# Late weight preparation reorganised around a deferred save list, with a longer initial wait in the query/key weight preparation

A Trainium2 kernel in Tile, reviewed for correctness before it was run.

## The reference

~~~python
import math
import jax, jax.numpy as jnp
from jax import lax
import numpy as np
D_MODEL = 1024
BATCH = 1
SEQ = 1024
DEPTH = 2
N_MIXERS = 2
N_A_LAYERS = (DEPTH + 1) // 2
N_B_LAYERS = DEPTH // 2
CHUNK = 128
GATE_WIDTH = D_MODEL
GATE_GROUPS = 8
GATE_GROUP_DIM = GATE_WIDTH // GATE_GROUPS
WINDOW_DILATIONS = ((128, 1), (512, 4), (2048, 16))
N_DIL_GROUPS = len(WINDOW_DILATIONS)
ATT_HEADS = 8
HEAD_DIM = 64
ATT_WIDTH = ATT_HEADS * HEAD_DIM
N_BUCKETS = 32
MAX_EXACT = N_BUCKETS // 2
REL_MAX_DISTANCE = max(w for w, _ in WINDOW_DILATIONS)
D_FF = 4 * D_MODEL
EPS = 1e-6
NEG_INF = -1e30
kernel_name = "interleaved_gmlp_dilated_attention_trunk"
def _rms_norm(x, g):
    xf = x.astype(jnp.float32)
    y = xf * lax.rsqrt(jnp.mean(xf * xf, axis=-1, keepdims=True) + EPS)
    return (y * g.astype(jnp.float32)).astype(x.dtype)
def _layer_norm(x, g, b):
    xf = x.astype(jnp.float32)
    mu = jnp.mean(xf, axis=-1, keepdims=True)
    xc = xf - mu
    y = xc * lax.rsqrt(jnp.mean(xc * xc, axis=-1, keepdims=True) + EPS)
    return (y * g.astype(jnp.float32) + b.astype(jnp.float32)).astype(x.dtype)
def _t5_bucket(distance):
    small = distance < MAX_EXACT
    nf = jnp.maximum(distance, 1).astype(jnp.float32)
    large = MAX_EXACT + (jnp.log(nf / MAX_EXACT) / math.log(REL_MAX_DISTANCE / MAX_EXACT)
                         * (N_BUCKETS - MAX_EXACT)).astype(jnp.int32)
    large = jnp.minimum(large, N_BUCKETS - 1)
    return jnp.where(small, distance, large)
def _chunk_gating_mixer(h, w_in, ln_g, ln_b, w_s, b_s, w_out):
    B_, S_, _ = h.shape
    uv = jax.nn.gelu(h @ w_in, approximate=False)
    u, v = jnp.split(uv, 2, axis=-1)
    v = _layer_norm(v, ln_g, ln_b)
    nc = S_ // CHUNK
    v = v.reshape(B_, nc, CHUNK, GATE_GROUPS, GATE_GROUP_DIM)
    causal = jnp.tril(jnp.ones((CHUNK, CHUNK), dtype=bool))
    w = jnp.where(causal[None], w_s, 0.0)
    mixed = jnp.einsum('gts,bnsgc->bntgc', w, v) + b_s.T[None, None, :, :, None]
    gate = mixed.reshape(B_, S_, GATE_WIDTH)
    return (u * gate) @ w_out
def _dilated_group(q, k, v, bias_table, window, dilation):
    B_, S_, H, hd = q.shape
    blk = window // dilation
    span = blk * dilation
    Sp = -(-S_ // span) * span
    nb = Sp // span
    def split(t):
        t = jnp.pad(t, ((0, 0), (0, Sp - S_), (0, 0), (0, 0)))
        return t.reshape(B_, nb, blk, dilation, H, hd)
    def with_prev(t):
        prev = jnp.pad(t, ((0, 0), (1, 0), (0, 0), (0, 0), (0, 0), (0, 0)))[:, :-1]
        return jnp.concatenate([prev, t], axis=2)
    qb = split(q)
    kc = with_prev(split(k))
    vc = with_prev(split(v))
    s = jnp.einsum('bnqrhc,bnkrhc->bnrhqk', qb, kc) * (HEAD_DIM ** -0.5)
    rel = blk + jnp.arange(blk)[:, None] - jnp.arange(2 * blk)[None, :]
    band = (rel >= 0) & (rel <= blk)
    bucket = _t5_bucket(jnp.clip(rel, 0, blk) * dilation)
    bias = jnp.transpose(bias_table[bucket], (2, 0, 1))
    first = (jnp.arange(nb)[:, None, None] == 0) & (jnp.arange(2 * blk)[None, None, :] < blk)
    valid = band[None] & ~first
    logits = jnp.where(valid[None, :, None, None], s + bias[None, None, None], NEG_INF)
    m = jnp.max(logits, axis=-1)
    p = jnp.exp(logits - m[..., None])
    den = jnp.sum(p, axis=-1)
    num = jnp.einsum('bnrhqk,bnkrhc->bnqrhc', p, vc)
    num = num.reshape(B_, Sp, H, hd)[:, :S_]
    den = jnp.transpose(den, (0, 1, 4, 2, 3)).reshape(B_, Sp, H)[:, :S_]
    m = jnp.transpose(m, (0, 1, 4, 2, 3)).reshape(B_, Sp, H)[:, :S_]
    return num, den, m
def _dilated_attention_mixer(h, w_qkv, w_out, rel_bias):
    B_, S_, _ = h.shape
    qkv = (h @ w_qkv).astype(jnp.float32).reshape(B_, S_, 3, N_DIL_GROUPS, ATT_HEADS, HEAD_DIM)
    rb = rel_bias.astype(jnp.float32)
    nums, dens, maxs = [], [], []
    for g, (window, dil) in enumerate(WINDOW_DILATIONS):
        n_, d_, m_ = _dilated_group(qkv[:, :, 0, g], qkv[:, :, 1, g], qkv[:, :, 2, g],
                                    rb[:, g * ATT_HEADS:(g + 1) * ATT_HEADS], window, dil)
        nums.append(n_)
        dens.append(d_)
        maxs.append(m_)
    m_all = jnp.max(jnp.stack(maxs), axis=0)
    scales = [jnp.exp(m_ - m_all) for m_ in maxs]
    num_sum = sum(n_ * c[..., None] for n_, c in zip(nums, scales))
    den_sum = sum(d_ * c for d_, c in zip(dens, scales))
    o = (num_sum / den_sum[..., None]).astype(h.dtype).reshape(B_, S_, ATT_WIDTH)
    return o @ w_out
def setup_inputs(seed: int = 0) -> dict:
    key = jax.random.key(seed)
    ks = jax.random.split(key, 16)
    f32 = jnp.float32
    nrm = lambda k, shape, s: jax.random.normal(k, shape, f32) * s
    qkv_cols = 3 * N_DIL_GROUPS * ATT_HEADS * HEAD_DIM
    return {
        "x": jax.random.normal(ks[0], (BATCH, SEQ, D_MODEL), f32),
        "mix_norm_g": 1.0 + nrm(ks[1], (DEPTH, D_MODEL), 0.05),
        "mlp_norm_g": 1.0 + nrm(ks[2], (DEPTH, D_MODEL), 0.05),
        "final_norm_g": 1.0 + nrm(ks[3], (D_MODEL,), 0.05),
        "a_w_in": nrm(ks[4], (N_A_LAYERS, D_MODEL, 2 * GATE_WIDTH), D_MODEL ** -0.5),
        "a_ln_g": 1.0 + nrm(ks[5], (N_A_LAYERS, GATE_WIDTH), 0.05),
        "a_ln_b": nrm(ks[6], (N_A_LAYERS, GATE_WIDTH), 0.02),
        "a_w_s": nrm(ks[7], (N_A_LAYERS, GATE_GROUPS, CHUNK, CHUNK), CHUNK ** -0.5),
        "a_b_s": 1.0 + nrm(ks[8], (N_A_LAYERS, GATE_GROUPS, CHUNK), 0.1),
        "a_w_out": nrm(ks[9], (N_A_LAYERS, GATE_WIDTH, D_MODEL), GATE_WIDTH ** -0.5),
        "b_w_qkv": nrm(ks[10], (N_B_LAYERS, D_MODEL, qkv_cols), D_MODEL ** -0.5),
        "b_w_out": nrm(ks[11], (N_B_LAYERS, ATT_WIDTH, D_MODEL), ATT_WIDTH ** -0.5),
        "rel_bias": nrm(ks[12], (N_BUCKETS, N_DIL_GROUPS * ATT_HEADS), 0.5),
        "w_up": nrm(ks[13], (DEPTH, D_MODEL, D_FF), D_MODEL ** -0.5),
        "w_down": nrm(ks[14], (DEPTH, D_FF, D_MODEL), D_FF ** -0.5),
    }
def reference(x, mix_norm_g, mlp_norm_g, final_norm_g, a_w_in, a_ln_g, a_ln_b, a_w_s, a_b_s,
              a_w_out, b_w_qkv, b_w_out, rel_bias, w_up, w_down):
    h = x
    for layer in range(DEPTH):
        y = _rms_norm(h, mix_norm_g[layer])
        j = layer // N_MIXERS
        if layer % N_MIXERS == 0:
            y = _chunk_gating_mixer(y, a_w_in[j], a_ln_g[j], a_ln_b[j], a_w_s[j], a_b_s[j], a_w_out[j])
        else:
            y = _dilated_attention_mixer(y, b_w_qkv[j], b_w_out[j], rel_bias)
        h = h + y
        y = _rms_norm(h, mlp_norm_g[layer])
        h = h + jnp.square(jax.nn.relu(y @ w_up[layer])) @ w_down[layer]
    return _rms_norm(h, final_norm_g)
_drawn_inputs = setup_inputs
def setup_inputs(seed=0):
    import zlib
    import numpy as np
    out = dict(_drawn_inputs(seed))
    spreads = {}
    factors = {'a_ln_g': 2.7, 'a_ln_b': 6.621}
    for name, (base, spread) in spreads.items():
        noise = np.random.default_rng([zlib.crc32(name.encode()), seed]).standard_normal(out[name].shape)
        drawn = base * np.exp(spread * noise) if base else spread * noise
        out[name] = __import__('jax').numpy.asarray(drawn.astype(out[name].dtype))
    for name, factor in factors.items():
        out[name] = (out[name] * factor).astype(out[name].dtype)
    return out
~~~

## The kernel before

This version passed the check below.

Parts that the change does not touch are left out, as marked.

~~~python
from contextlib import ExitStack, nullcontext
import numpy as np
import concourse.bass as bass
import concourse.tile as tile
from concourse import mybir
from concourse._compat import with_exitstack
from concourse.masks import make_identity
F32 = mybir.dt.float32
F32R = mybir.dt.float32r
AF = mybir.ActivationFunctionType
ALU = mybir.AluOpType
PSUM = bass.MemoryType.PSUM
DRAM = bass.MemoryType.DRAM
P = 128
D = 1024
S = 1024
HALF = 512
KT = D // P
EPS = 1e-6
NEG = 1e30
BIG = 3.0e38
DIL = (1, 4, 16)
VEC = 384
# ... lines 24 to 30 left out
class Flow:
# ... lines 32 to 37 left out
    def ready(self, s):
        ev, at = s[1]
        if ev is None:
            return at
        return None if ev.t is None else ev.t + at
    def step(self, s):
        try:
# ... lines 45 to 48 left out
    def pump(self):
        while True:
            for s in self.side:
                at = self.ready(s)
                if at is not None and at <= self.t:
                    self.step(s)
                    break
# ... lines 56 to 60 left out
    def until(self, there):
        while not there():
            at = [a for a in (self.ready(s) for s in self.side) if a is not None]
            self.t = max(self.t, min(at))
            self.pump()
    def drain(self):
        while self.side:
            at = [a for a in (self.ready(s) for s in self.side) if a is not None]
            self.t = max(self.t, min(at))
            self.pump()
ORDER = (1, 2, 0)
COL = 0.422
TRANSPOSE = 115.0
PRIO = 60
WARM = 11
MMB = 3
OPEN = 5
WHOLE = 6
FIRST = 6
LATER = (2, 4, 6)
CALM = (1600.0, 1600.0, 1200.0, 1600.0)
PREPARED = ((1, 2, 3, 4, 5), (6, 7, 8, 10), (9, 11))
PACE = (2100.0, 2500.0, 1900.0, 3500.0)
LAT = dict(sum=2600.0, rms=2600.0, tile=1600.0, gate=8500.0, soft=5500.0, turn=4200.0, fe=1300.0, v=2000.0, qk=4200.0, merge=2600.0, out=700.0, fex=3.0, ve=1600.0, vd=6000.0, ex=15000.0)
@with_exitstack
def trunk(ctx: ExitStack, tc: tile.TileContext, xT, w_u, w_v, w_o, w_s, b_s, w_qkv, w_vt, w_bo, rel,
# ... lines 87 to 89 left out
    const = ctx.enter_context(tc.tile_pool(name="const", bufs=1))
    slots = ctx.enter_context(tc.tile_pool(name="slots", bufs=37))
    wpool = ctx.enter_context(tc.tile_pool(name="wpool", bufs=8))
    tpool = ctx.enter_context(tc.tile_pool(name="tpool", bufs=13))
    small = ctx.enter_context(tc.tile_pool(name="small", bufs=3))
    psm = ctx.enter_context(tc.tile_pool(name="psm", bufs=MMB, space=PSUM))
    psa = ctx.enter_context(tc.tile_pool(name="psa", bufs=8 - MMB, space=PSUM))
    dram = ctx.enter_context(tc.tile_pool(name="dram", bufs=2, space=DRAM))
    ctx.enter_context(tc.manual_schedule(engines={mybir.EngineType.PE}))
    def temp():
        return tpool.tile([P, HALF], F32, tag="t", name="t")
    def spare():
        return tpool.tile([P, HALF], F32, tag="b", name="b", bufs=2)
    def rtemp():
        return tpool.tile([P, HALF], F32R, tag="t", name="tr")
    def slot(shape=(P, S), dtype=F32, name="s"):
        return slots.tile(list(shape), dtype, tag="s", name=name)
# ... lines 107 to 118 left out
    def wpair(name="wp"):
        return Pair(wpool.tile([P, 2, HALF], F32R, tag="w", name=name))
    def raw():
        return tpool.tile([P, HALF], F32, tag="r", name="r", bufs=4)
    def load(src, t=None):
        src, n = src if isinstance(src, list) else [src], 0
        t = raw() if t is None else t
        for x in src:
            nc.sync.dma_start(t[:, n:n + x.shape[1]], x)
            n += x.shape[1]
        return t[:, 0:n]
    def mm_bank():
        return psm.tile([P, HALF], F32, tag="mm", name="mm")
    def at_bank():
        return psa.tile([P, HALF], F32, tag="at", name="at")
    def matmul(out, lhsT, rhs, passes=1, **kw):
        nc.tensor.matmul(out, lhsT, rhs, **kw)
        n = 1
        for d in rhs.shape[1:]:
            n *= d
        flow.pe(max(n, 64) * COL * passes)
    def transpose(out, src):
        nc.tensor.transpose(out, src, ident)
        flow.pe(TRANSPOSE)
    vec = const.tile([P, 7, KT], F32, name="vec")
    nc.scalar.dma_start(vec, vecs)
    ident = const.tile([P, P], F32, name="ident")
    make_identity(nc, ident)
    ones = const.tile([P, P], F32, name="ones")
    nc.vector.memset(ones, 1.0)
    scalars = small.tile([P, 2], F32, name="scalars", bufs=1)
# ... lines 150 to 153 left out
    idle = psa.tile([P, HALF], F32, tag="at", name="idle")
# ... lines 155 to 159 left out
    def weight(src, own=None):
        lo = wpool.tile([P, D], F32R, tag="w", name="wlo")
        hi = wpool.tile([P, D], F32R, tag="w", name="whi")
        for i in range(2):
            split(hi[:, half(i)], lo[:, half(i)], load(src[:, half(i)], own and own()))
        return hi, lo
    def mm(bank, w, cols, x, ks=None):
        hi, lo = w
        n = len(cols)
        for k in range(n) if ks is None else ks:
            c = cols[k]
            flow.until(lambda: len(x) > k)
            matmul(bank, hi[:, c], x[k][0], start=(k == 0), stop=False)
            matmul(bank, hi[:, c], x[k][1], start=False, stop=False)
            matmul(bank, lo[:, c], x[k][0], start=False, stop=(k == n - 1))
            flow.pump()
    KCOLS = [blk(k) for k in range(KT)]
    roots = []
    def rsqrt(src, scale, out=None):
        n = src.shape[1]
        sd = small.tile([P, n], F32, tag="sd", name="sd")
        roots.append(nc.scalar.activation(sd, src, AF.Sqrt, bias=eps, scale=scale).ins)
        v = small.tile([P, n], F32, tag="rv", name="rv")
        nc.vector.tensor_scalar(v, src, scale, EPS, op0=ALU.mult, op1=ALU.add)
        r = small.tile([P, n], F32, tag="rr", name="rr")
        nc.vector.reciprocal(r, sd)
        a = small.tile([P, n], F32, tag="ra", name="ra")
        nc.vector.tensor_tensor(a, r, v, op=ALU.mult)
        nc.vector.scalar_tensor_tensor(a, a, -0.5, r, op0=ALU.mult, op1=ALU.mult)
        q = small.tile([P, n], F32, tag="rq", name="rq") if out is None else out
        nc.vector.scalar_tensor_tensor(q, a, 1.5, r, op0=ALU.add, op1=ALU.mult)
        return q
    class Square:
# ... lines 193 to 195 left out
        def add(self, k):
# ... lines 197 to 201 left out
            elif k < KT - 1:
                nc.gpsimd.tensor_tensor(self.acc, self.acc, sq, op=ALU.add)
            elif self.n < HALF or len(self.first) > 1:
                self.parts.append(sq)
            else:
                nc.vector.tensor_tensor(self.acc, self.acc, sq, op=ALU.add)
        def rms(self, out=None):
            ps = at_bank()
            nb = self.n // P
            for b in range(nb):
                for i, x in enumerate(self.parts):
                    matmul(ps[:, b:b + 1], x[:, blk(b)], ones[:, 0:1], passes=2, start=(i == 0),
                           stop=(i == len(self.parts) - 1))
            with tc.high_priority(offset=PRIO):
                return rsqrt(ps[:, 0:nb], 1.0 / D, out)
# ... lines 217 to 244 left out
    SEVEN = (1, 5, 7, 6, 2, 3, 4)
    def three(bank, w, c, x, start, stop, own=slice(0, HALF), **kw):
        matmul(bank, w.hi[:, c], x.hi[:, own], start=start, stop=False, **kw)
        matmul(bank, w.hi[:, c], x.lo[:, own], start=False, stop=False, **kw)
        matmul(bank, w.lo[:, c], x.hi[:, own], start=False, stop=stop, **kw)
    def product(bank, w, xs, more=False):
        for k, x in enumerate(xs):
            three(bank, w, blk(k), x, not more and k == 0, k == len(xs) - 1, skip_group_check=True)
            flow.pump()
    class Weights:
        def __init__(self, src, own=None, place=None, order=(5, 6, 2, 7, 3)):
            self.own, self.place, self.order = own or raw, place or wpair, order
            self.w = {}
            self.r = {ij: load(src(*ij), self.own()) for ij in ((1, 0), (1, 1), (0, 0), (0, 1))}
        def __getitem__(self, p):
            return self.w[p]
# ... lines 261 to 280 left out
    def plain(layer, q):
        w = {}
        for j in range(2):
            for i in range(2):
                w[i, j] = wpair().split(load(w_up[layer, q, i, j]))
        return w
    class Terms:
# ... lines 288 to 306 left out
        def second(self, sq, gi):
# ... lines 308 to 311 left out
            for k in range(4):
                yield self.there[k], 0
                y, x, (y0, y1) = [], [], (self.kept[k][:, j, :] for j in range(2))
                for j in range(2):
                    o = 4 * j + k
                    t = raw()
                    nc.vector.scalar_tensor_tensor(t, h[o][:, sq.cols], vec[:, gi, o:o + 1], pb, op0=ALU.mult, op1=ALU.mult)
                    y.append(t)
# ... lines 320 to 323 left out
                nc.gpsimd.tensor_tensor(y0, y[1], y[0], op=ALU.subtract)
                nc.gpsimd.tensor_tensor(y1, y1, t2, op=ALU.subtract)
                yield 2 * LAT["tile"]
                for j in range(2):
                    self.blocks[j, 1].append(x[j])
                self.t[5].append(pair("t1").split(t1))
                self.t[6].append(pair("t2").split(t2))
        def second_plain(self, sq, gi):
            r = sq.rms()
            yield LAT["rms"]
            pb = spread(r)
            self.more = [slot((P, 2, HALF), F32, "keep") for _ in range(4)]
            for k in range(4):
                for j in range(2):
                    o, y = 4 * j + k, self.more[k][:, j, :]
                    nc.vector.scalar_tensor_tensor(y, h[o][:, sq.cols], vec[:, gi, o:o + 1], pb, op0=ALU.mult, op1=ALU.mult)
                    x = pair().split(y)
                    yield LAT["tile"]
                    self.blocks[j, 1].append(x)
        def differences(self, pace):
            tt = nc.vector.tensor_tensor
            for k in range(4):
                yield self.there[k], 0
                (y00, y10), (y01, y11) = ((t[k][:, 0, :], t[k][:, 1, :]) for t in (self.kept, self.more))
                for p, out, a, b in ((5, y00, y01, y00), (7, y01, y11, y01), (6, y11, y11, y00), (4, y10, y10, y11)):
                    tt(out, a, b, op=ALU.subtract)
                    self.t[p].append(pair(f"t{p}").split(out))
                    yield pace
        def rest(self, n=3):
            for k, x in enumerate(self.kept):
                self.t[7].append(pair("t3").split(x[:, 0, :]))
                if k < n:
                    self.t[4].append(pair("t4").split(x[:, 1, :]))
        def last(self):
            t4 = temp()
            nc.gpsimd.tensor_copy(t4, self.kept[3][:, 1, :])
            return lambda: self.t[4].append(pair("t4").split(t4))
    def start_terms(sq, s, gi, terms):
        flow.add((terms.second if s else terms.first)(sq, gi), LAT["sum"])
    wd = {(i, p): dram.tile([P, 2, HALF], F32, name=f"wd{i}_{p}", bufs=1) for i in sum(PREPARED, ()) for p in SEVEN}
    def prepare(unit_list, pace, own=temp):
        tt = nc.vector.tensor_tensor
        for i in unit_list:
            n = 3 * (i // 3 * 3 + ORDER[i % 3])
            r00, r10, r01, r11 = (load(w_qkv[n + a][:, half(b)], own()) for a, b in ((0, 0), (1, 0), (0, 1), (1, 1)))
            yield max(pace, 8000.0) if own is raw else pace
            def put(p, src):
                hi, lo = rtemp(), rtemp()
                split(hi, lo, src)
                for e, t in enumerate((hi, lo)):
                    nc.sync.dma_start(wd[i, p][:, e, :], t.bitcast(F32))
            put(1, r00)
            tt(r10, r10, r11, op=ALU.add)
            tt(r00, r10, r00, op=ALU.subtract)
            yield pace
            put(6, r00)
            yield pace
            put(5, r10)
            tt(r10, r11, r00, op=ALU.subtract)
            yield pace
            put(2, r01)
            tt(r01, r01, r00, op=ALU.subtract)
            yield pace
            for p, src in ((7, r10), (3, r01), (4, r11)):
                put(p, src)
                yield pace
    LATE = {("dl", 0, a): w_dl[0, a] for a in range(4)}
    LATE.update({("up", q, i, j): (w_up[1, q, i, j]) for q in range(2) for j in range(2) for i in range(2)})
    LATE.update({("bo", hp, b): w_bo[hp][:, half(b)] for hp in range(4) for b in range(2)})
    LATE.update({("vt", k): w_vt[0, k] for k in range(KT)})
    LATE.update({("dl", 1, a): w_dl[1, a] for a in range(4)})
    wl = {key: dram.tile([P, 2, HALF], F32, name="wl" + "_".join(map(str, key)), bufs=1) for key in LATE}
    def prepare_late():
        def fetch(src):
            r = rtemp()
            return r, load(src, r.bitcast(F32))
        keys = list(LATE)
        held = fetch(LATE[keys[0]])
        yield
        for n, key in enumerate(keys):
            lo, r = held
            if n + 1 < len(keys):
                held = fetch(LATE[keys[n + 1]])
            hi = rtemp()
            split(hi, lo, r)
            for e, t in enumerate((hi, lo)):
                nc.sync.dma_start(wl[key][:, e, :], t.bitcast(F32))
            yield
    coming_late = prepare_late()
    def late(*key, place=None):
        w = (place or wpair)()
        nc.sync.dma_start(w.t.bitcast(F32), wl[key])
        return w
    vg = {}
    wsh = slot((P, 8, P), F32R, "wsh")
    wsl = slot((P, 8, P), F32R, "wsl")
    rb = slot((P, 8, P), F32, "rb")
    rsb = slot(name="rsb")
    rs = const.tile([P, 8], F32, name="rs")
    ys = [[], []]
    sq = [Square(half(0)), Square(half(1))]
    def load_x(s, k):
        nc.sync.dma_start(h[k][:, half(s)], xT[k * P:(k + 1) * P, half(s)])
    def scaled(s, k):
        x, g = h[k][:, half(s)], vec[:, 0, k:k + 1]
        hi, lo = pair().both()
        if (s, k) == (0, 0):
            nc.vector.tensor_scalar(hi, x, g, None, op0=ALU.mult)
        else:
            nc.scalar.activation(hi, x, AF.Copy, scale=g)
        nc.vector.scalar_tensor_tensor(lo, x, g, hi.bitcast(F32), op0=ALU.mult, op1=ALU.subtract)
        ys[s].append((hi, lo))
        sq[s].add(k)
    def spread_rms(s):
        pb = spread(rs[:, 4 * s:4 * s + 4])
        nc.scalar.activation(rsb[:, half(s)], pb, AF.Copy)
        yield 0
    gate_raw = []
    def gate_loads():
        for i in range(2):
            w3 = spare().rearrange("p (g t) -> p g t", g=4)
            nc.scalar.dma_start(w3, w_s[:, 4 * i:4 * i + 4, :])
            gate_raw.append(w3)
        nc.scalar.dma_start(rb.rearrange("p m t -> p (m t)"), b_s.partition_broadcast(P))
    def gate_weights():
        one = rtemp()[:, 0:P]
        nc.scalar.activation(one, ones, AF.Copy)
        for i, w3 in enumerate(gate_raw):
            nc.gpsimd.affine_select(w3, w3, pattern=[[0, 4], [1, P]], compare_op=ALU.is_ge, fill=0.0,
                                    base=0, channel_multiplier=-1)
            split(wsh[:, 4 * i:4 * i + 4, :], wsl[:, 4 * i:4 * i + 4, :], w3)
        yield 6000
        for i in range(2):
            ps = at_bank()
            for e, w in enumerate((wsh, wsl)):
                matmul(ps, one, w[:, 4 * i:4 * i + 4, :], start=e == 0, stop=e == 1)
            for g in range(4):
# ... lines 461 to 466 left out
    def spatial():
        for n in range(8):
            yield v_done[n], 600
            v = vg[n]
            st = small.tile([P, 2, 6], F32, tag="bn", name="bn")
            for i in range(2):
                nc.vector.bn_stats(st[:, i, :], v[:, i * HALF:(i + 1) * HALF])
            mv = small.tile([P, 2], F32, tag="mv", name="mv")
# ... lines 475 to 477 left out
            for i in range(2):
                t, hi, lo = temp(), rtemp(), rtemp()
                c = slice(i * HALF, (i + 1) * HALF)
                nc.vector.tensor_scalar(t, v[:, c], mv[:, 0:1], r, op0=ALU.subtract, op1=ALU.mult)
# ... lines 482 to 499 left out
    def v_out(banks, chunks):
        for n in chunks:
# ... lines 502 to 507 left out
            v_done[n].t = v_done[n].t or flow.t
    for gi, chunks in enumerate(((0, 1, 2), (3, 4, 5), (6, 7))):
        banks = {}
        for k in range(KT):
# ... lines 512 to 532 left out
            if k == 0:
                for i, n in enumerate(chunks):
                    for f in range(2):
                        banks[n, f] = mm_bank() if 2 * i + f >= 6 - MMB else at_bank()
            order = [(e, i, n, f) for i, n in enumerate(chunks) for f in range(2) for e in range(3)]
            if gi == 0 and k == 0:
                order.sort(key=lambda t: (t[0], t[3]))
            for e, i, n, f in order:
                x, c = ys[n // 4][k], blk(n % 4)
# ... lines 542 to 567 left out
    for tiles in ((0, 1, 2), (3,), (4,), (5, 6, 7)):
# ... lines 569 to 571 left out
        for s in range(2):
            for i, m in enumerate(tiles):
                b = mm_bank()
                mm(b, w[i], KCOLS, ys[s])
                flow.until(lambda: gated[4 * s + 3].t is not None)
                u_out(m, s, b)
            if tiles[-1] == 7:
# ... lines 579 to 581 left out
    for tiles in ((0, 1), (2,), (3,), (4, 5, 6, 7)):
        w = [weight(w_o[m]) for m in tiles]
        for s in range(2):
            for i, m in enumerate(tiles):
                b = mm_bank()
                mm(b, w[i], KCOLS, us[s])
# ... lines 588 to 594 left out
    def hidden_tile(k, what):
        if (k, what) not in hidden:
            hidden[k, what] = dram.tile([P, HALF], F32, tag=f"hid{k}_{what}", name=f"hid{k}_{what}", bufs=1)
        return hidden[k, what]
    def kept(k, terms):
        for what, t in terms.items():
            nc.sync.dma_start(hidden_tile(k, what), t)
    def squared(t, src=None):
        nc.scalar.activation(t, t if src is None else src, AF.Relu)
        nc.scalar.activation(t, t, AF.Square)
    def hidden_terms(q, c11, c21, c12, c22, t2, store=True):
# ... lines 606 to 616 left out
    def mlp(layer, x, first, last, stored=None):
# ... lines 618 to 623 left out
        for s in range(2):
# ... lines 625 to 627 left out
            order = [(j, k) for j in range(2) for k in range(4)] if s == 0 else [(j, k) for k in range(4) for j in range(2)]
            for n, (j, k) in enumerate(order):
                xs = x.blocks[j, s]
                flow.until(lambda: len(xs) > k)
                for b, (q, i) in zip(banks, tiles):
                    three(b, first[q][i, j], blk(k), xs[k], n == 0, n == 7)
# ... lines 634 to 645 left out
        def opening(q, w, more):
# ... lines 647 to 660 left out
            evacuated = nc.scalar.activation(c22, d, AF.Copy).ins
            if q == 2:
                with tc.issue_after(evacuated):
                    t4 = x.last()
                    more()
            b = at_bank()
            product(b, w[6], x.t[6])
            if q > 2:
                more()
            nc.vector.tensor_tensor(u, u, b, op=ALU.add)
            e = at_bank()
            product(e, w[7], x.t[7])
            if q > 2:
                more()
            emptied = nc.vector.tensor_tensor(c22, c22, e, op=ALU.add).ins
            if q == 2:
                with tc.issue_after(evacuated), tc.issue_after(emptied):
                    t4()
                    more()
                    more()
                    held_terms(1)
            nc.vector.tensor_tensor(c22, c22, u, op=ALU.add)
            squared(c22)
            product(a, w[2], x.t[2], True)
            more()
            c11 = temp()
            squared(c11, a)
            product(d, w[3], x.t[3], True)
            more()
            c12 = temp()
            nc.vector.tensor_tensor(c12, u, d, op=ALU.add)
            squared(c12)
            product(e, w[4], x.t[4], True)
            c21 = temp()
            nc.vector.tensor_tensor(c21, u, e, op=ALU.add)
            squared(c21)
            return c11, c21, c12, c22
        for q in range(2, 16):
            down = Down(layer) if q == 15 else None
            wn = down.weights(0) if down else up_weights(q + 1)
            forward, calls = ahead(wn), [0]
            def more():
                forward()
                calls[0] += 1
                if layer == 0 and q >= OPEN and calls[0] in LATER:
                    next(coming_late, None)
            more()
            if q < OPEN:
                c11, c21, c12, c22 = opening(q, w, more)
            else:
                a = at_bank()
                product(a, w[1], x.t[1])
                more()
                sums = mm_bank()
                with tc.high_priority(offset=PRIO):
                    nc.scalar.activation(sums, a, AF.Copy)
                if down:
                    down.take(14, held, SEVEN[:4])
                d = at_bank()
                product(d, w[5], x.t[5])
                more()
                c22 = temp()
                nc.scalar.activation(c22, d, AF.Copy)
                if down:
                    down.take(14, held, SEVEN[4:])
                product(sums, w[6], x.t[6], True)
                more()
                c12 = temp()
                with tc.high_priority(offset=PRIO):
                    nc.scalar.activation(c12, sums, AF.Copy)
                if down:
                    down.early(SEVEN[:4])
                product(a, w[2], x.t[2], True)
                more()
                c11 = temp()
                squared(c11, a)
                product(sums, w[7], x.t[7], True)
                more()
                nc.vector.tensor_tensor(c22, c22, sums, op=ALU.add)
                squared(c22)
                if down:
                    down.early(SEVEN[4:])
                product(d, w[3], x.t[3], True)
                more()
                nc.vector.tensor_tensor(c12, c12, d, op=ALU.add)
                squared(c12)
                product(sums, w[4], x.t[4], True)
                c21 = temp()
                squared(c21, sums)
            if q < 14:
                hidden_terms(q, c11, c21, c12, c22, temp())
            elif q == 14:
                held = hidden_terms(q, c11, c21, c12, c22, temp(), False)
            else:
                kept(q, {(0, 0): c11, (1, 0): c21, (0, 1): c12, (1, 1): c22})
            w = wn
        down.run(w)
        down.close(last, stored)
    class Down:
        def __init__(self, layer):
# ... lines 761 to 763 left out
            self.u = {}
            self.todo = [(t % 4, range(max(0, t - 3), min(t, 14) + 1)) for t in range(18)]
            self.todo[13], self.todo[17] = (1, range(10, 13)), (1, range(13, 15))
        def weights(self, t, **kw):
# ... lines 768 to 779 left out
        def early(self, which):
            src = {}
            for n, p in enumerate(which):
                if n % 2 == 0:
                    two = slot((P, 2, HALF), F32, "hr")
                src[p] = load(hidden_tile(0, p), two[:, n % 2, :])
            self.take(0, src, which)
        def inputs(self, t, which):
            k = self.order[t] if t < 15 else 0
            if k:
                self.take(k, {p: load(hidden_tile(k, p), temp()) for p in which}, which)
        def run(self, w):
            for t, (a, ks) in enumerate(self.todo):
                hs = {(i, s): h[a + 4 * i][:, half(s)] for i in range(2) for s in range(2)}
                wn = None
                if t < 17:
                    wn = self.weights(t + 1, **(dict(own=temp, place=pair) if t == 16 else {}))
                more = ahead(wn)
                more()
# ... lines 799 to 844 left out
        def ends(self, s):
# ... lines 846 to 848 left out
            for j in range(2):
                self.xe[j, s] = pair("xe").split(load(hidden_tile(15, (j, s)), temp()))
        def close(self, last, stored=None):
            for cols, after in last:
                s, n = cols.start // HALF, cols.stop - cols.start
                own = slice(cols.start - s * HALF, cols.stop - s * HALF)
                sq = Square(cols)
                for o in range(8):
                    b = mm_bank()
                    for j in range(2):
                        three(b[:, 0:n], self.we[o % 4], blk(2 * (o // 4) + j), self.xe[j, s], j == 0, j == 1, own)
                        flow.pump()
                    add_h(o, cols, b[:, 0:n])
                    if stored:
                        nc.sync.dma_start(stored[o][s], h[o][:, cols])
                    sq.add(o)
                after(sq, self.emptied)
    tab = small.tile([33, 24], F32, name="tab", bufs=1)
    nc.vector.memset(tab[32:33, :], NEG)
    nc.scalar.dma_start(tab[0:32, :], rel)
    tabs = [small.tile([33, 24], F32R, name=f"tab{e}", bufs=1) for e in range(2)]
    split(*tabs, tab)
    bvec = dram.tile([8, 3, VEC], F32, name="bvec", bufs=1)
    def bias_rows():
        for g in range(3):
            raw = temp()
            nc.scalar.dma_start(raw[0:33, 0:VEC], onehot[:, g, :])
            yield 12000
            oh = rtemp()
            nc.scalar.activation(oh[0:33, 0:VEC], raw[0:33, 0:VEC], AF.Copy)
            yield 6000
            ps = at_bank()
            for e, t in enumerate(tabs):
                matmul(ps[0:8, 0:VEC], t[:, 8 * g:8 * g + 8], oh[0:33, 0:VEC], start=e == 0, stop=e == 1)
            bv = temp()
            nc.vector.tensor_copy(bv[0:8, 0:VEC], ps[0:8, 0:VEC])
            nc.sync.dma_start(bvec[:, g, :], bv[0:8, 0:VEC])
    def value_weights(r, place=None):
        if r == 0:
            return [late("vt", k) for k in range(KT)]
        return [(place or wpair)().split(load(w_vt[r, k])) for k in range(KT)]
    flow.add(bias_rows(), 120000.0)
    firsts = []
    terms_a = Terms()
    hd = [[dram.tile([P, HALF], F32, name=f"hd{m}_{s}", bufs=1) for s in range(2)] for m in range(KT)]
# ... lines 894 to 900 left out
    def bias_tile(hp, g):
# ... lines 902 to 904 left out
        if g < 2:
            nc.sync.dma_start(rev.rearrange("p (a b) -> p a b", a=2),
                              bass.AP(tensor=bvec.tensor, offset=off, ap=[[1, P], [3 * VEC, 2], [1, 2 * P]]))
        else:
            nc.vector.memset(rev[:, 0:2 * P], NEG)
            for r in range(2):
                nc.sync.dma_start(
                    rev[64 * r:64 * r + 64, 0:2 * P].rearrange("p (a b) -> p a b", a=2)[:, :, 64 - 64 * r:128 - 64 * r],
                    bass.AP(tensor=bvec.tensor, offset=off + 64, ap=[[1, 64], [3 * VEC, 2], [1, 64]]))
# ... lines 914 to 920 left out
    def permuted(t, s, g):
# ... lines 922 to 925 left out
        return t.rearrange("p (r q) -> p q r", r=d)[:, s * n:(s + 1) * n, :]
    def own(t, g):
        return t if g == 0 else t.rearrange("p (q r) -> p q r", r=DIL[g])
    units = [(hp, g) for hp in range(4) for g in ORDER]
    NU = len(units)
    class Unit:
        pass
    U = []
# ... lines 934 to 941 left out
    vd = [dram.tile([S, 4, 4, 64], F32, name=f"vd{r}", bufs=1) for r in range(3)]
    unit_w = [{} for _ in range(NU)]
    AHEAD = 7
    def unit_weights():
        tt = nc.gpsimd.tensor_tensor
        for i, w in enumerate(unit_w):
            if (i, 1) in wd:
                for p in (1, 5, 6, 2, 7, 3, 4):
                    t = wpool.tile([P, 2, HALF], F32R, tag="w", name="wp")
                    nc.sync.dma_start(t.bitcast(F32), wd[i, p])
                    w[p] = Pair(t)
                    yield
                continue
            n = 3 * (U[i].hp * 3 + U[i].g)
            r00, r10, r01, r11 = (load(w_qkv[n + a][:, half(b)]) for a, b in ((0, 0), (1, 0), (0, 1), (1, 1)))
            def put(p, src):
                w[p] = wpair().split(src, nc.gpsimd)
# ... lines 959 to 977 left out
    def all_values():
        ws, wn = firsts, []
        for r in range(3):
            if r == 1:
                flow.add(prepare(PREPARED[1], PACE[2]))
            for s in range(2):
                ks = range(KT) if s == 0 else [4 * j + k for k in range(4) for j in range(2)]
                banks = [mm_bank() if s == 0 and x < 3 else at_bank() for x in range(4)]
                for n, k in enumerate(ks):
                    y = terms_a.blocks[k // 4, s]
                    flow.until(lambda: len(y) > k % 4)
                    for b, bank in enumerate(banks):
                        x, w, c = y[k % 4], ws[k], blk(b)
                        matmul(bank, x.hi[:, c], w.hi, start=(k == 0), stop=False)
# ... lines 992 to 994 left out
                    if s and r < 2:
                        wn.append((k, wpair().split(load(w_vt[r + 1, k]))))
                    elif s and n < AHEAD:
                        more()
                for b, bank in enumerate(banks):
                    v = slot((P, 4, 4, 64), F32R, "vs")
                    p4 = bank.rearrange("p (u a c) -> p u a c", u=4, a=2)
                    hi, lo = v[:, :, 0:4:3, :], v[:, :, 1:3, :]
                    nc.scalar.activation(hi, p4, AF.Copy)
                    nc.vector.tensor_tensor(lo, p4, hi.bitcast(F32), op=ALU.subtract)
                    nc.sync.dma_start(vd[r][blk(4 * s + b)], v.bitcast(F32))
            if r == 0:
                flow.add(terms_a.differences(PACE[1]))
            ws, wn = dict(wn), []
    def v_load(i):
# ... lines 1010 to 1014 left out
        for e in range(2):
            t = u.V[e].bitcast(F32).rearrange("p b a c -> p b (a c)")
            if u.g == 0:
                nc.sync.dma_start(t, src.rearrange("(e b p) a c -> e p b (a c)", e=2, p=P)[e])
            elif u.g == 1:
                nc.sync.dma_start(t, src.rearrange("(e p b) a c -> e p b (a c)", e=2, p=P)[e])
            else:
                x = src.rearrange("(q e b r) a c -> e r q b (a c)", q=64, e=2, b=4)
                for r in range(2):
                    nc.sync.dma_start(t[64 * r:64 * r + 64], x[e, r])
        yield LAT["vd"]
        u.v.t = flow.t
    def place(g, kb):
        return (kb % 2, kb // 2) if g == 1 else (kb // 4, kb % 4)
    def unit_qk(i):
# ... lines 1030 to 1048 left out
        def total(x0, x1, t=None):
            t = temp() if t is None else t
            with tc.high_priority(offset=PRIO):
                nc.vector.tensor_tensor(t, x0, x1, op=ALU.add)
# ... lines 1053 to 1069 left out
        more()
        halves(0, 0, own(a, g))
        product(sums, w[7], x[7], True)
        more()
        if i > 0:
            flow.until(lambda: U[i - 1].scored.t is not None)
        if i < NU - 1:
            U[i + 1].bias = bias_turn(*U[i + 1].rev)
        halves(1, 1, own(total(k1, sums, k1), g))
        product(d, w[3], x[3], True)
        more()
        halves(0, 1, own(total(q1, d, q1), g))
        product(sums, w[4], x[4], True)
        more()
        halves(1, 0, own(sums, g))
        u.q, u.k = qk[0], qk[1]
        u.qk.t = flow.t
    def geometry(g, j):
        if g == 2:
            keys = [(2 * j, 1), (2 * j + 1, 1)]
        elif g == 1:
            keys = [(2 * j, 1), (2 * j, 2)]
        else:
            keys = [(2 * j - 1, 2) if j else (0, 1), (2 * j, 2)]
        at = [0, keys[0][1] * P]
        return keys, at, at[1] + keys[1][1] * P
    def scores(u, j):
        keys, at, width = geometry(u.g, j)
        sb = [at_bank(), at_bank()]
        for i in range(2):
            kc = blk(*keys[i])
            c = slice(at[i], at[i] + keys[i][1] * P)
            for a, b in ((0, 0), (0, 1), (1, 0)):
                for hd in range(2):
# ... lines 1104 to 1107 left out
        for hd in range(2):
            p = temp()
            for i in range(2):
                w = keys[i][1] * P
                c = slice(at[i], at[i] + w)
                m, dn = u.st[:, 2 * j + i, hd, 0:1], u.st[:, 2 * j + i, hd, 1:2]
# ... lines 1114 to 1119 left out
        return ps
    def turned(u, j, ps, last=False):
        _, _, width = geometry(u.g, j)
        out = []
        for p in ps:
            pt = at_bank()
            for b in range(width // P):
                transpose(pt[:, blk(b)], p[:, blk(b)])
            ph, pl = pair("p").both() if last else (rtemp(), rtemp())
            with tc.high_priority(offset=PRIO):
                split(ph[:, :width], pl[:, :width], pt[:, :width])
            out.append((ph, pl))
        return out
    def values(u, j, pts):
        keys, at, _ = geometry(u.g, j)
        parts = {}
        for i in range(2):
            for x in range(keys[i][1]):
                parts.setdefault(keys[i][0] + x, []).append((at[i] + x * P, i * P))
        pv = at_bank()
        for hd in range(2):
            lst = list(parts.items())
            for n, (kb, cs) in enumerate(lst):
                pc, oc, w = cs[0][0], hd * 2 * P + cs[0][1], len(cs) * P
                tv, at_ = place(u.g, kb)
# ... lines 1145 to 1162 left out
    def scorer():
        for n, (i, j) in enumerate(seq):
            u = U[i]
            if j == 0:
                yield u.qk, LAT["qk"]
                u.st = small.tile([P, 8, 2, 2], F32, tag=f"st{u.g}", name=f"st{u.g}", bufs=2)
# ... lines 1169 to 1208 left out
    def exchange(u):
        g = u.g
        sc = dram.tile([S, 4], F32, tag=f"sc{g}", name=f"sc{g}")
# ... lines 1212 to 1219 left out
        e = small.tile([P, 8, 2, 2], F32, tag=f"ex{g}", name=f"ex{g}", bufs=1)
# ... lines 1221 to 1224 left out
    def merge(hp, i):
# ... lines 1226 to 1232 left out
        mn = small.tile([P, 4, 2], F32, tag="mn", name="mn", bufs=2)
        nc.vector.tensor_tensor(mn, e[0][:, :, :, 0], e[1][:, :, :, 0], op=ALU.min)
        nc.vector.tensor_tensor(mn, mn, e[2][:, :, :, 0], op=ALU.min)
        f = small.tile([P, 3, 4, 2], F32, tag="f", name="f", bufs=2)
# ... lines 1237 to 1239 left out
        dn = small.tile([P, 4, 2], F32, tag="dn", name="dn", bufs=2)
        d2 = small.tile([P, 4, 2], F32, tag="d2", name="d2", bufs=2)
# ... lines 1242 to 1282 left out
        N = us_[0].N[:, half(i)]
# ... lines 1284 to 1291 left out
    def split_N(hp, i):
        t = slot((P, 2, HALF), F32R, "o")
        N = [u for u in U if u.hp == hp and u.g == 0][0].N
        split(t[:, 0, :], t[:, 1, :], N[:, half(i)])
        if hp < 3:
            od = dram.tile([P, 2, HALF], F32, name=f"od{hp}_{i}", bufs=1)
# ... lines 1298 to 1436 left out
def kernel(**inputs):
# ... lines 1438 to 1467 left out
    for name, v in arrays.items():
        v = np.ascontiguousarray(v)
        maps[f"in_{name}"] = v
        args.append(nc.dram_tensor(f"in_{name}", v.shape, mybir.dt.from_np(v.dtype), kind="ExternalInput").ap())
    args.append(nc.dram_tensor("outT", (D, S), F32, kind="ExternalOutput").ap())
# ... lines 1473 to 1477 left out
~~~

## The change

The late weights are split into high and low parts during the first MLP and parked in DRAM for later phases. The change separates the split from the two stores: each step queues its stores, and the next step issues them first, so the sync queue does not reach a store whose split is still pending. The helper `fetch` moves to the outer level, where `placed` and `save` are added. The preparation that loads into the `raw` tiles also waits longer before its first split, giving its loads time to land.

~~~diff
--- before.py
+++ after.py
@@ -365,9 +365,9 @@
         tt = nc.vector.tensor_tensor
         for i in unit_list:
             n = 3 * (i // 3 * 3 + ORDER[i % 3])
             r00, r10, r01, r11 = (load(w_qkv[n + a][:, half(b)], own()) for a, b in ((0, 0), (1, 0), (0, 1), (1, 1)))
-            yield max(pace, 8000.0) if own is raw else pace
+            yield max(pace, 18000.0) if own is raw else pace
             def put(p, src):
                 hi, lo = rtemp(), rtemp()
                 split(hi, lo, src)
                 for e, t in enumerate((hi, lo)):
@@ -392,23 +392,28 @@
     LATE.update({("bo", hp, b): w_bo[hp][:, half(b)] for hp in range(4) for b in range(2)})
     LATE.update({("vt", k): w_vt[0, k] for k in range(KT)})
     LATE.update({("dl", 1, a): w_dl[1, a] for a in range(4)})
     wl = {key: dram.tile([P, 2, HALF], F32, name="wl" + "_".join(map(str, key)), bufs=1) for key in LATE}
+    def fetch(src):
+        r = rtemp()
+        return r, load(src, r.bitcast(F32))
+    unsaved = []
+    def save():
+        for dst, t in unsaved:
+            nc.sync.dma_start(dst, t.bitcast(F32))
+        unsaved.clear()
+    def placed(dst, held):
+        lo, r = held
+        hi = rtemp()
+        split(hi, lo, r)
+        unsaved.extend((dst[:, e, :], t) for e, t in enumerate((hi, lo)))
     def prepare_late():
-        def fetch(src):
-            r = rtemp()
-            return r, load(src, r.bitcast(F32))
         keys = list(LATE)
         held = fetch(LATE[keys[0]])
         yield
         for n, key in enumerate(keys):
-            lo, r = held
-            if n + 1 < len(keys):
-                held = fetch(LATE[keys[n + 1]])
-            hi = rtemp()
-            split(hi, lo, r)
-            for e, t in enumerate((hi, lo)):
-                nc.sync.dma_start(wl[key][:, e, :], t.bitcast(F32))
+            last, held = held, fetch(LATE[keys[n + 1]]) if n + 1 < len(keys) else None
+            placed(wl[key], last)
             yield
     coming_late = prepare_late()
     def late(*key, place=None):
         w = (place or wpair)()
@@ -702,8 +707,9 @@
             def more():
                 forward()
                 calls[0] += 1
                 if layer == 0 and q >= OPEN and calls[0] in LATER:
+                    save()
                     next(coming_late, None)
             more()
             if q < OPEN:
                 c11, c21, c12, c22 = opening(q, w, more)
~~~

## The check

The check is the build for the chip, then a run in the instruction-level simulator with its race detector on. The run must end, and the outputs must be finite and agree with the reference within bounds. The ways it can end:

A. it passes
B. a data race: two accesses to the same memory (SBUF, PSUM or DRAM) that nothing orders, a PSUM bank conflict among them
C. a semaphore race: a wait that different increments can meet, or an increment or clear that is not ordered with a wait and can change what the wait sees
D. deadlock or hang: instructions wait on each other for ever, whether the build finds the cycle, the simulator stops, or the run times out
E. NaN or inf turns up in an output or on the way
F. wrong values: finite, but they differ from the reference by more than the check allows
G. a read of memory that was never written or still holds another tile's data, or an access out of bounds
H. the build refuses the kernel: no space, an operand or instruction that the hardware rules do not allow, or a check of the builder such as low-precision accumulation
I. the chip stops the program with an error

## The review, before the run

**Trips of the late generator (least trusted place).**
`LATE` holds 4 keys for `("dl", 0, a)`, 8 for `up`, 8 for `bo`, 8 for `vt` (`KT` = 8) and 4 for `("dl", 1, a)`. That is 32 keys. `prepare_late` spends its first `next` on `fetch(LATE[keys[0]])` and then one per key, so 33 calls are needed.

The visible caller is `more()` under `layer == 0 and q >= OPEN and calls[0] in LATER`. With `OPEN = 5` and `range(2, 16)`, q runs from 5 to 15, which is 11 trips. In a trip through the non-opening branch `more()` is called 7 times, so counts 2, 4 and 6 each occur once. This gives 11 × 3 = 33 calls, an exact fit with no spare.

The old body stored in the same step as the split, so call 33 wrote key 31. The new body only queues: `unsaved.extend(...)`. The flush is `save()`, which runs before `next(coming_late, None)`. Call k therefore stores what call k−1 placed.

- Call 33 (q = 15, `calls[0]` = 6) stores key 30 and places key 31, `("dl", 1, 3)`.
- The seventh `more()` of q = 15 is not in `LATER`.
- In layer 1 the guard `layer == 0` is false.
- No hidden line can flush the list, because `save` and `unsaved` are new and the diff shows their only uses. A hidden loop that drained `coming_late` after the MLP would not flush it either.

The two DMAs into `wl["dl", 1, 3]` are never emitted.

**Who reads it.**
`late` does `nc.sync.dma_start(w.t.bitcast(F32), wl[key])`. The `dl` entries match the four tiles `self.we[o % 4]` in `Down.close`. The layer-1 `Down` would load `("dl", 1, 3)`, and its `close` would multiply it into rows `o` = 3 and 7 of `h`. The line that builds `we` is hidden, but the entry has no other evident purpose. The DRAM tile has its own name and `bufs=1`, and no write. Either the tile framework or the simulator objects to the read, or NaN spreads through `add_h`, the final norm's sum of squares and the output.

**Other keys.**
Keys 0 to 30 are each stored one step later, still within layer 0's q loop. The first four, `("dl", 0, a)`, are stored by q = 6, well before layer 0's close. `("vt", k)` and `up` are stored before their phases. DRAM read-after-write on these tiles is tracked by Tile.

**`t` slots (13).**
The late path now holds `hi`, `lo` and the next `r` between steps, which is 3 tiles. Beside them stand `c11`, `c21`, `c12`, `c22` and scratch tiles. At q = 15 five of the seven tiles in `held` take `t` slots, which plus these 3 make 8. The queued stores depend only on their own split, not on any later `t` tile, so the scheduler can issue them and free the slots. No cycle found.

**`split(hi, lo, r)` in place.**
`lo` and `r` are the same tile, as before. Fetching the next tile before the current split keeps the old order. The conditional expression takes `last` from the old `held`, since the right side is evaluated first. Safe.

**The 18000 wait.**
This applies only when `own is raw`. All units from 1 to 11 are in `PREPARED`, so `unit_weights` uses `raw` only for unit 0. The call is probably the one for units (9, 11) at pace 3500. It delays each unit by 10 µs, about 20 µs in all, against late units. A finish after the reader's code would be another unwritten read, but the margin looks large.

**PSUM, semaphores, dtypes.**
No PSUM bank, accumulation flag or matmul changes. Tile generates all waits. The bitcast F32 stores have the same shape as before, `dst[:, e, :]` against `[P, HALF]`.

Chances: A 5%, B 2%, C 1%, D 5%, E 16%, F 2%, G 60%, H 8%, I 1%.

Forecast: G

## The result

The version produced NaN or inf.

~~~text
NonfiniteError: wldl_1_3_220 has 131072 nan elements, 100%
~~~

## The repair

A later version passed the same check. Against the failing version:

~~~diff
--- before.py
+++ after.py
@@ -704,18 +704,20 @@
             down = Down(layer) if q == 15 else None
             wn = down.weights(0) if down else up_weights(q + 1)
             forward, calls = ahead(wn), [0]
             def more():
                 forward()
                 calls[0] += 1
                 if layer == 0 and q >= OPEN and calls[0] in LATER:
                     save()
                     next(coming_late, None)
+                if layer == 0 and q == 15 and calls[0] == 7:
+                    save()
             more()
             if q < OPEN:
                 c11, c21, c12, c22 = opening(q, w, more)
             else:
                 a = at_bank()
                 product(a, w[1], x.t[1])
                 more()
                 sums = mm_bank()
                 with tc.high_priority(offset=PRIO):
~~~

## Why

**The fault.** The change splits one step of `prepare_late` in two. `placed` computes the high and low parts and only queues their stores, in `unsaved.extend((dst[:, e, :], t) for e, t in enumerate((hi, lo)))`. The stores are issued by `save()`, and its only call stands just before `next(coming_late, None)` in `more()`. Each step therefore stores what the step before it placed, and the last placement needs one more `save()` after it.

**The count.**
- `LATE` has 4 keys `("dl", 0, a)`, 8 `up`, 8 `bo`, 8 `vt` (`KT` is 8) and 4 `("dl", 1, a)`, which is 32. The last key, index 31, is `("dl", 1, 3)`.
- The first `next` only fetches key 0. Step k, from k = 2, places key k − 2, so key 31 is placed by step 33.
- With `OPEN = 5`, q runs from 5 to 15 in layer 0, which is 11 trips. `LATER = (2, 4, 6)` gives three steps a trip, 33 in all.
- Step 33 falls at q = 15 with `calls[0]` equal to 6. Its `save()` runs first and stores key 30. Its `next` then queues key 31.
- The seventh `more()` of that trip is not in `LATER`, and in layer 1 `layer == 0` is false. No later `save()` exists.

In the version before, the stores were issued in the same step as the split. The same 33 steps were then exactly enough.

**The message.** The tile names are built by `"wl" + "_".join(map(str, key))`, so `wldl_1_3_220` is the tile of `("dl", 1, 3)`, with a suffix added. It holds 128 × 2 × 512 = 131072 elements, and the tool counts 131072 NaN, 100%. Both halves are missing, which fits two stores that were never emitted. A bad split or a race could have left part of the tile finite. The simulator fills unwritten memory with NaN, and this tile has its own name and `bufs=1`, so no earlier data stood in it.

**The repair.** It adds one branch to `more()`: `if layer == 0 and q == 15 and calls[0] == 7:` followed by `save()`. A trip through the non-opening branch calls `more()` seven times, so this runs once, one call after key 31 was queued. It is still inside the q loop of layer 0, ahead of `down.run(w)`. It issues the two missing stores, so the tile is really written. This is a cure and not a silencing of the check. The repaired version passed.

The repair ties the flush to the seventh call of the trip q = 15. If the range of q or the number of calls in a trip changed, the flush could be missed or come before the last placement, and with fewer than 33 steps some keys would not be placed at all. A `save()` after the loop inside `prepare_late` would by the count above need a 34th `next`, which is not made. A `save()` after the loop over q would not depend on the call number (not run, and its effect on the `t` slots is not examined).

**What has nothing to do with it.** The longer wait `max(pace, 18000.0) if own is raw else pace`, the move of `fetch` to the outer level and the new form of the `held` assignment all remain in the version that passed.

**What is not settled.** The line that loads `("dl", 1, 3)` is among those left out. The `late` helper and `self.we[o % 4]` in `close` suggest a load in the second layer's `Down`. The message does not say whether the NaN was found at that load or in a check of the tile itself. The first tensor to be reported is the DRAM tile, not an output.

## On a chip

It would do harm: by the code, the two stores into `wl["dl", 1, 3]` are never issued, so any load of that tile would fetch whatever bytes lie in that DRAM, and a product made with them would be wrong unless they happened to hold the right values, with nothing in the code shown to report it. This rests on the code alone, and on the reader being the hidden load in `Down`; no run on a chip is shown.

## The review in hindsight

The review named the cause and the tile. The deciding step was counting 33 calls against 33 needed and then observing "Call k therefore stores what call k−1 placed", which leaves key 31 queued for ever. The repair's condition, `calls[0] == 7` at q = 15, lands on the very call the review said was not in `LATER`.

It chose another letter, G at 60% against 16% for E. What went wrong is the weight given to the first half of "Either the tile framework or the simulator objects to the read, or NaN spreads through `add_h`". As written, that sentence left both outcomes open; the forecast then put a refusal of the read far above NaN without giving a reason.

The tile is made with `dram.tile(..., bufs=1)` under its own name. It holds no earlier tile's bytes, so the refusal of stale slots cannot apply, and it is not PSUM, so written-bits do not either. Of those simulator behaviours the NaN fill of unwritten memory remains, and here it came up as a nonfinite tensor. Here the tile itself was named.

## What to carry to other kernels

When a change turns an immediate store into one that a later step flushes, count the steps to the end and find the flush that follows the last item. A loop whose step count was an exact fit before has no spare step for the deferred work. In this simulator an unwritten DRAM tile with no earlier owner came up as NaN across the whole tile, so a 100% NaN count on a named tile is a reason to look first for a store that was never issued; it does not prove one, since NaN can also be stored.
